# A change to a kernel

A Trainium2 kernel in raw Bass. Each change is traced through the code before it is run; then its result is given, and at the end why.

## The inputs

From the reference program:

~~~python
D_MODEL = 1024
BATCH = 1
SEQ = 256
DEPTH = 2
CTX_LEN = 256
GRID_W = 64
N_EVEN = (DEPTH + 1) // 2
N_ODD = DEPTH // 2
EPS = 1e-6
CONV_W = 3
SSD_HEADS = 8
SSD_HEAD_DIM = 64
SSD_INNER = SSD_HEADS * SSD_HEAD_DIM
SSD_GROUPS = 2
SSD_STATE = 64
SSD_CHUNK = 128
SSD_CONV_DIM = SSD_INNER + 2 * SSD_GROUPS * SSD_STATE
ATT_Q_HEADS = 8
ATT_KV_HEADS = 2
ATT_HEAD_DIM = 64
ATT_BLOCK = 128
WINDOW = 128
ROPE_THETA = 10000.0
ML_HEADS = 8
ML_QK_DIM = 64
ML_V_DIM = 128
ML_CHUNK = 128
ML_INNER = ML_HEADS * ML_V_DIM
ML_QKV = 2 * ML_HEADS * ML_QK_DIM + ML_INNER
N_EXPERTS = 16
N_GROUPS = 4
TOPK_GROUP = 1
TOP_K = 2
D_EXPERT = 512
EVEN_SIZES = (SSD_INNER, SSD_CONV_DIM, 2 * SSD_HEADS, ATT_Q_HEADS * ATT_HEAD_DIM, ATT_KV_HEADS * ATT_HEAD_DIM, ATT_KV_HEADS * ATT_HEAD_DIM)
EVEN_IN = sum(EVEN_SIZES)
EVEN_MIX = SSD_INNER + ATT_Q_HEADS * ATT_HEAD_DIM
ODD_SIZES = (ML_QKV, ML_INNER, 2 * ML_HEADS, 2 * ML_HEADS)
ODD_IN = sum(ODD_SIZES)
~~~

The reference program's inputs, by name, type and shape:

~~~text
x: float32 [1, 256, 1024]
c: float32 [1, 1024]
ctx: float32 [1, 256, 1024]
c_ctx: float32 [1024]
router_w: float32 [1024, 16]
router_b: float32 [16]
norm_mix: float32 [2, 1024]
norm_ffn: float32 [2, 1024]
w_mod: float32 [2, 1024, 6144]
b_mod: float32 [2, 6144]
ev_w_in: float32 [1, 1024, 2064]
ev_conv_w: float32 [1, 3, 768]
ev_conv_b: float32 [1, 768]
ev_dt_bias: float32 [1, 2, 8]
ev_a_log: float32 [1, 2, 8]
ev_d_skip: float32 [1, 8]
ev_ssd_norm: float32 [1, 512]
ev_q_norm: float32 [1, 64]
ev_k_norm: float32 [1, 64]
ev_sink: float32 [1, 8]
ev_w_out: float32 [1, 1024, 1024]
od_w_in: float32 [1, 1024, 3104]
od_conv_w: float32 [1, 3, 2048]
od_conv_b: float32 [1, 2048]
od_igate_b: float32 [1, 2, 8]
od_fgate_b: float32 [1, 2, 8]
od_head_norm: float32 [1, 1024]
od_w_out: float32 [1, 1024, 1024]
moe_w1: float32 [2, 16, 1024, 512]
moe_w3: float32 [2, 16, 1024, 512]
moe_w2: float32 [2, 16, 512, 1024]
~~~

## The kernel

This version passes the check below. Parts that the changes do not touch are left out, as marked.

~~~python
import concourse.bass as bass
from concourse import mybir
from concourse.alu_op_type import AluOpType as ALU
import numpy as np
F32 = mybir.dt.float32
BF16 = mybir.dt.bfloat16
U32 = mybir.dt.uint32
ACT = mybir.ActivationFunctionType
AX = mybir.AxisListType
P = 128
D = 1024
KD = D // P
NT = 4
TOK = NT * P
STREAM = 256
# ... lines 16 to 26 left out
DV = 128
VA = DV + 1
E = 16
FE = 512
KF = FE // P
RMAX = TOK // P
NCOL = RMAX * E
NSLOT = 4
MSLOT = 8
ARENA_SLOTS = range(2, 6)
# ... lines 37 to 41 left out
def hybrid_program(nc, x, c, ctx, c_ctx, router_w, router_b, norm_mix, norm_ffn, w_mod, b_mod,
# ... lines 43 to 47 left out
    def S(name):
        if name not in sems:
            sems[name] = nc.alloc_semaphore(name)
        return sems[name]
# ... lines 52 to 57 left out
    def sb(name, shape, dt=F32):
        return nc.alloc_sbuf_tensor(name, shape, dt)
    ring = sb("ring", [P, NSLOT, 4096])
    xres = sb("xres", [P, NT, D])
    cf = sb("cf", [P, const_f.shape[1]])
    cb = sb("cb", [P, const_b.shape[1]], BF16)
    colsa = sb("colsa", [P, 72])
    colsb = sb("colsb", [P, 64])
    spad = sb("spad", [P, KD, 32])
    bcol = sb("bcol", [P, 4, 2 * MODC])
# ... lines 68 to 74 stand in the diff
    ssdn = sb("ssdn", [P, SSD_IN])
    qkw = sb("qkw", [P, 10, 64])
    hnorm = sb("hnorm", [P, D])
    stat = sb("stat", [P, 64])
# ... lines 79 to 93 stand in the diff
    edesc = cf[:, 144:160]
    tokid = cf[:, 160:164]
# ... lines 96 to 107 stand in the diff
    arena = sb("arena", [P, AREA])
    def view(at, shape, dt=F32):
        n = int(np.prod(shape))
        assert at + n <= AREA, (at + n, AREA)
        v = arena[:, at:at + n]
        names = "abcd"[:len(shape)]
        if len(shape) == 1:
            return v
        return v.rearrange(f"p ({' '.join(names)}) -> p {' '.join(names)}", **dict(zip(names, shape)))
# ... lines 117 to 140 left out
    qT = view(4096, [4, TOK])
    kT2 = view(6144, [2, TOK])
    kdup = view(7168, [NT, 4, 64])
    ptb = [view(16384 + 2048 * i, [4, 2, 2, P]) for i in range(2)]
# ... lines 145 to 154 stand in the diff
    def cols(w, a, b):
        return w[:, a:b].rearrange("(k p) n -> p k n", p=P), (b - a) * KD
# ... lines 157 to 171 left out
    def slot(i, n, k=KD):
        return ring[:, i % NSLOT, 0:k * n].rearrange("p (k n) -> p k n", k=k)
# ... lines 174 to 180 stand in the diff
        if e == 0:
            return int(kind == "w3")
# ... lines 183 to 193 left out
    pe_more, act_more, dve_more, pool_more, sp_more = (counter() for _ in range(5))
    pe, act, dve, pool, sp = nc.tensor, nc.scalar, nc.vector, nc.gpsimd, nc.sync
    def dve_step(ins):
        ins.then_inc(S("dve_step"), 1)
        dve.wait_ge(*dve_more("dve_step"))
    def act_step(ins):
        ins.then_inc(S("act_step"), 1)
        act.wait_ge(*act_more("act_step"))
    def pool_step(ins):
        ins.then_inc(S("pool_step"), 1)
        pool.wait_ge(*pool_more("pool_step"))
# ... lines 205 to 213 left out
    PARAMS = [
# ... lines 215 to 219 left out
    ]
    PARAMS += [
# ... lines 222 to 228 stand in the diff
        (ssdn[:, :], ev_ssd_norm[0].partition_broadcast(P)),
        (qkw[:, 0, :], ev_q_norm[0].partition_broadcast(P)),
        (qkw[:, 8, :], ev_k_norm[0].partition_broadcast(P)),
        (hnorm[:, :], od_head_norm[0].partition_broadcast(P)),
# ... lines 233 to 238 left out
    PARAMS_IN = 16 * len(PARAMS)
    def act_setup():
        act.wait_ge(*act_more("cols_ready"))
        act.activation(stat2[:, 0, 0:16], colsa[:, 32:48], ACT.Exp, scale=-1.0).then_inc(S("c_exp"), 1)
    def act_setup_rest():
        act.wait_ge(S("params"), PARAMS_IN)
        act.activation(rowpar[:, 4:5], rowpar[:, 1:2], ACT.Exp).then_inc(S("c_exp"), 1)
    def pe_setup():
        pe.wait_ge(S("first_params"), 16 * len(FIRST_PARAMS))
        pe.transpose(psum[:, 0, 0:16], rc[0:16, :], ident[0:16, 0:16]).then_inc(S("cols_full"), 1)
    def pe_setup_rest():
        pe.wait_ge(S("params"), PARAMS_IN)
# ... lines 251 to 253 left out
        for b in range(4):
            mm = pe.transpose(psum[:, 5, P + 2 * MODC * b:P + 2 * MODC * (b + 1)], brow[0:2 * MODC, P * b:P * b + P],
                              ident[0:2 * MODC, 0:2 * MODC])
# ... lines 257 to 262 stand in the diff
        dve.wait_ge(*dve_more("cols_ready"))
        dve.wait_ge(*dve_more("c_exp"))
# ... lines 265 to 298 left out
    def act_mod(m):
        act.wait_ge(*act_more("mod_full"))
        if m > 0:
            act.wait_ge(*act_more("modcol_full"))
        act.activation(modrow[:], bank(7), ACT.Copy).then_inc(S("modrow_ready"), 1)
# ... lines 304 to 332 left out
    def act_rstd(n):
        v, y = stat2[:, 0, 0:n], stat2[:, 1, 0:n]
        act.wait_ge(*act_more("var_ready"))
# ... lines 336 to 359 left out
    def act_evac_ht(l, which, tiles, k):
        act.wait_ge(*act_more("ht_full", 1 if k == 0 else 2))
        for dst, src, a, b in ht_halves(l, which, tiles, k):
# ... lines 363 to 397 left out
    def pe_in_even():
        done, at = [], None
        for i, (kind, b, who) in enumerate(IN_EVEN):
# ... lines 401 to 403 left out
            bk = i % 6
            pos = EV0 + {"xbc": b // 4, "dt": 1, "kv": 2, "q": 3, "z": 4}[kind]
            if pos != at:
                weights_here(pos)
                at = pos
# ... lines 409 to 424 left out
        for i, (kind, b, who) in enumerate(IN_EVEN):
# ... lines 426 to 438 left out
    def act_conv():
        for b in range(6):
            act.wait_ge(*act_more("conv_ready"))
            act.activation(xbcT[:, b, :], xbcT[:, b, :], ACT.Silu).then_inc(S("conv_done"), 1)
    def dve_conv(dst, src, wcol, bcol):
        dst = dst.rearrange("p (s n) -> p s n", s=src.shape[1])
# ... lines 445 to 498 left out
    def act_log1p_exp(e):
        act.wait_ge(*act_more("row_dve"))
        act.activation(e, e, ACT.Exp, scale=-1.0).then_inc(S("row_act"), 1)
    def act_log1p_ln(w):
        act.wait_ge(*act_more("row_dve"))
        act.activation(w, w, ACT.Ln).then_inc(S("row_act"), 1)
    def rows(a, q):
# ... lines 506 to 533 left out
    def act_ssd_rows():
# ... lines 535 to 537 left out
        act.wait_ge(*act_more("row_dve"))
# ... lines 539 to 569 left out
    def act_ssd_prepare():
        act.wait_ge(S("qk_normed"), 1)
        for t in range(NT):
            act.wait_ge(*act_more("pre_full"))
            act.activation(xs[:, t, :], bank(t), ACT.Copy).then_inc(S("xs_ready"), 1)
        act.wait_ge(*act_more("pre_full", 6))
        act.activation(eb.rearrange("p s r -> p (s r)"), bank(3, 4 * ROWS), ACT.Copy).then_inc(S("xs_ready"), 1)
# ... lines 577 to 650 left out
    def act_ssd():
        for i in range(8):
            for g in range(2):
                act.wait_ge(*act_more("arg_ready"))
# ... lines 655 to 657 left out
    def dve_ssd():
        for i, (st, d) in enumerate(SSD_ITER):
# ... lines 660 to 665 left out
            if st < 3:
                dve.wait_ge(*dve_more("state_full"))
                for g in range(2):
                    a = slice(64 * g, 64 * g + 64)
                    v = sbd[d][a, 256 * g:256 * g + 256]
                    col = DIR1 * d + 4 * g
# ... lines 672 to 702 left out
    def act_ssd_out():
        for t in range(NT):
            act.wait_ge(*act_more("yz_ready"))
# ... lines 706 to 854 left out
    def act_grow(streams, rows):
        for s in streams:
            for half in range(2):
                act.wait_ge(*act_more("grow_full"))
                act.activation(rows[s][:, 512 * half:512 * half + 512], bank(6 + half), ACT.Copy).then_inc(S("grow_done"), 1)
# ... lines 860 to 923 left out
    def pe_in_odd():
# ... lines 925 to 928 left out
        def transposes(j):
            kind, b = IN_ODD[j]
            pe.wait_ge(S("conv_done"), 6 + j + 1)
            bk = 4 + j % 2
# ... lines 933 to 938 left out
        at = None
        for j, (kind, b) in enumerate(IN_ODD):
            bk = (j + 2) % 4
# ... lines 942 to 946 left out
            if pos != at:
                weights_here(pos)
                at = pos
# ... lines 950 to 971 left out
    def act_in_odd():
        act_log1p_exp(rows(sqo, 2))
        act.wait_ge(*act_more("raw_cleared"))
        act_more("in_full", EVEN_FILLS + 2)
        def silu(j):
            kind, b = IN_ODD[j]
            v = accv[:, j % 4, :] if kind == "v" else (qTo if kind == "q" else kTo)[:, b, :]
            act.wait_ge(*act_more("conv_ready"))
            act.activation(v, v, ACT.Silu).then_inc(S("conv_done"), 1)
        for j, (kind, b) in enumerate(IN_ODD):
# ... lines 982 to 985 left out
            act.wait_ge(*act_more("in_full"))
            if j >= 4:
                act.wait_ge(S("conv_ready"), 6 + j - 3)
            bk = (j + 2) % 4
            if kind == "q":
                act.activation(rawo[:, j % 4, 1, 1:STREAM + 1], bank(bk, STREAM), ACT.Copy).then_inc(S("raw_ready"), 1)
# ... lines 992 to 997 left out
        for n in range(4):
            act.wait_ge(*act_more("in_full"))
            act.activation(og[:, n % 2, 512 * (n // 2):512 * (n // 2) + 512], bank((18 + n) % 4), ACT.Tanh, scale=0.5
                           ).then_inc(S("og_done"), 1)
    def dve_in_odd():
# ... lines 1003 to 1014 left out
        def tok(j):
# ... lines 1016 to 1018 left out
            dst = ktok[:, :, P * b:P * b + P] if kind == "k" else vaug[:, :, b, 0:DV]
            dve.tensor_copy(dst, src).then_inc(S("tok_done"), 1)
        for j, (kind, b) in enumerate(IN_ODD):
# ... lines 1022 to 1043 left out
    def dve_od_rows():
# ... lines 1045 to 1072 left out
        for q in (b, w4, d5):
            last = dve.memset(q[:, 0:STREAM], 0.0)
            dve_step(last) if q is not d5 else last.then_inc(S("row_dve"), 1)
# ... lines 1076 to 1081 left out
    def act_od_rows():
        v, f, b, w4, d5 = (rows(sqo, q) for q in range(5))
        act.wait_ge(*act_more("row_dve"))
# ... lines 1085 to 1087 left out
        act.activation(w4, w4, ACT.Exp, scale=-1.0)
        act.activation(d5, d5, ACT.Exp)
        act.activation(SPA[:, 0:3], SPA[:, 0:3], ACT.Exp).then_inc(S("row_act"), 1)
    def pe_ml_prepare():
# ... lines 1092 to 1102 left out
        for n in range(4):
            t, odd = n // 2, n % 2
# ... lines 1105 to 1189 left out
    def dve_ml():
# ... lines 1191 to 1208 left out
        for i, (st, d) in enumerate(SSD_ITER):
            t = tile_of(st, d)
            if st >= 2:
# ... lines 1212 to 1230 left out
                dst = hacc[:, t - 2, :] if d == first_dir(t) else num
# ... lines 1232 to 1251 left out
    def act_ml():
        for i in range(4):
            for g in range(2):
                act.wait_ge(*act_more("arg_ready"))
# ... lines 1256 to 1275 left out
    def act_ml_out():
        for t in OUT_ORDER:
            act_rstd(H)
            for half in range(2):
                act.wait_ge(*act_more("cat_full"))
                act.activation(catT[:, 4 * half:4 * half + 4, P * (t + 2):P * (t + 3)], bank(2 * t + half).rearrange("p (b n) -> p b n", b=4),
                               ACT.Copy).then_inc(S("cat_act"), 1)
    def rtv(at, shape):
# ... lines 1284 to 1293 stand in the diff
        mm.then_inc(S("score4_full"), 1)
        pe.wait_ge(*pe_more("srow_ready"))
# ... lines 1296 to 1314 left out
        mm.then_inc(S("pos_full"), 1)
# ... lines 1316 to 1323 stand in the diff
        act.wait_ge(*act_more("score4_full"))
        act.wait_ge(S("modcol_full"), 2 * MODC)
        act.activation(modrow[:, 0:n], bank(4, n), ACT.Copy).then_inc(S("srow_ready"), 1)
        act.wait_ge(*act_more("neg_ready"))
        v = rtv(0, [NT, E])[:, 0:len(tiles), :]
        act.activation(v, v, ACT.Exp, scale=-1.0).then_inc(S("sig_exp"), 1)
        for i, t in enumerate(tiles):
            act.wait_ge(*act_more("back_full"))
            act.activation(htok[:, t, :].rearrange("p (b n) -> p b n", b=2), psum[:, 2 * (i % 2):2 * (i % 2) + 2, :], ACT.Copy
# ... lines 1333 to 1345 stand in the diff
        mx, mn, c23 = (rtv(448 + 32 * j, [NT, 4, 2])[:, 0:n] for j in range(3))
# ... lines 1347 to 1353 stand in the diff
        dve.tensor_reduce(sc, bank(5, P * n).rearrange("p (t g r) -> p t r g", t=n, g=4)[:, :, 0:E, :], AX.X, ALU.add
# ... lines 1355 to 1382 left out
        dve.tensor_tensor(maskb[:, 0:n, :], oh1, oh2, ALU.add).then_inc(S("mask_ready"), 1)
# ... lines 1384 to 1391 stand in the diff
            dve_step(dve.tensor_tensor(t16, pos, oh, ALU.mult))
            dve_step(dve.tensor_reduce(p1[:, :, j:j + 1], t16, AX.X, ALU.add))
            dve.tensor_tensor(slot1[:, j, 0:n, :], bc(iotab.unsqueeze(1), n, P), bc(p1[:, :, j:j + 1], n, P), ALU.is_equal
                              ).then_inc(S("dve_step" if j == 0 else "slot1_ready"), 1)
            if j == 0:
# ... lines 1397 to 1406 stand in the diff
        dve_step(dve.scalar_tensor_tensor(p1, q1, -float(P), p1, ALU.mult, ALU.add))
# ... lines 1408 to 1415 stand in the diff
            dve_step(dve.tensor_reduce(one[:, :, j:j + 1], t16, AX.X, ALU.add))
        dve_step(dve.tensor_tensor(s1, one[:, :, 0:1], one[:, :, 1:2], ALU.add))
        dve_step(dve.reciprocal(s1, s1))
# ... lines 1419 to 1428 stand in the diff
        pool.wait_ge(S("hstored"), 16 * (NT * l + n))
    def pool_table(l, tiles):
# ... lines 1431 to 1444 stand in the diff
    def expert_weights(l, kind, e):
        w, landed, n = home(l, load_of(kind, e))
        pe.wait_ge(landed, n)
# ... lines 1448 to 1463 stand in the diff
    def either(eng, l, e, full, narrow):
        with eng.If(long_list(eng, l, e)):
            full(l, e)
# ... lines 1467 to 1496 stand in the diff
        w = expert_weights(l, "w2", e)
# ... lines 1498 to 1511 left out
    def pe_moe(l):
# ... lines 1513 to 1612 stand in the diff
            sp.wait_ge(*wait)
        sp.dma_start(dst, src).then_inc(S(f"w_ready{pos % NSLOT}"), 16)
# ... lines 1615 to 1618 left out
    EXPERT_USES = [(kind, sem) for kind, sem in (("w1", "h1_full"), ("w3", "h3_full"), ("w2", "y_full"))]
    def used_by_moe(l):
        at = {}
        for e in range(E):
            for kind, sem in EXPERT_USES:
                at[load_of(kind, e)] = (sem, E * l + e + 1)
# ... lines 1625 to 1641 left out
    def sp_before(l):
        if l == 0:
            for dst, src in FIRST_PARAMS:
                sp.dma_start(dst, src).then_inc(S("first_params"), 16)
        srcs, base = (before0, 0) if l == 0 else (before1, OD0)
        for i, (src, _) in enumerate(srcs):
            sp_load(base + i, src, free_wait(base + i))
            if l == 0 and i == 2:
                for dst, src in TOKENS:
                    sp.dma_start(dst, src).then_inc(S("tokens_in"), 16)
            if l == 0 and i == NSLOT - 1:
                sp.wait_ge(S("zeroed"), 1)
                for dst, src in PARAMS:
                    sp.dma_start(dst, src).then_inc(S("params"), 16)
    def sp_moe(l):
        order = sorted((load_of(kind, e), kind, e) for kind in ("w1", "w3", "w2") for e in range(E))
        for i, kind, e in order:
            src = expert_src(l, kind, e)
            dst, landed, _ = home(l, i)
            free = arena_free(l, i) if i % MSLOT in ARENA_SLOTS else free_wait(ring_pos(l, i))
            sp.wait_ge(*free)
            sp.dma_start(dst.rearrange("p (k n) -> p k n", k=src.shape[1]), src).then_inc(landed, 16)
    def extra_rounds(eng, l, tiles, body, ahead=None):
        eng.wait_ge(S("rows_ready"), l + 1)
        longest = eng.value_load(flag[0:1, l:l + 1], min_val=0, max_val=TOK)
# ... lines 1667 to 1673 left out
    def extra(l, name):
        return S(f"extra_{name}{l}")
    XPOS = [MOE_BASE[l] + IN_RING for l in range(2)]
    def sp_extra(l, tiles):
        def ahead():
            sp.wait_ge(S("y_full"), E * (l + 1))
        def body(r, e, n):
            sp.wait_ge(S("rows_ready"), l + 1)
            sp.wait_ge(extra(l, "turn"), n + 1)
            for i, kind in enumerate(("w1", "w3", "w2")):
                src = expert_src(l, kind, e)
                dst = ring[:, (XPOS[l] + i) % NSLOT, :].rearrange("p (k n) -> p k n", k=src.shape[1])
                sp.dma_start(dst, src).then_inc(extra(l, "w"), 16)
            sp.wait_ge(S("rows_ready"), l + 1)
            sp.wait_ge(extra(l, "y"), n + 1)
        extra_rounds(sp, l, tiles, body, ahead)
# ... lines 1690 to 1710 stand in the diff
            for j in range(2):
                w = slot(XPOS[l] + j, 512)
                for k in range(KD):
                    mm = pe.matmul(bank(j), xT[0][:, k, :], w[:, k, :], start=k == 0, stop=k == KD - 1)
# ... lines 1715 to 1721 stand in the diff
            for half in range(2):
                for k in range(KF):
                    mm = pe.matmul(bank(2 + half), aT[0][:, k, :], w[:, k, 512 * half:512 * half + 512], start=k == 0, stop=k == KF - 1)
            mm.then_inc(extra(l, "y"), 1)
        extra_rounds(pe, l, tiles, body, lambda: pe_drained(l))
# ... lines 1727 to 1746 stand in the diff
            dve.tensor_copy(yb[0][:, 0:512], bank(2))
            dve.tensor_copy(yb[0][:, 512:1024], bank(3)).then_inc(extra(l, "yout"), 1)
        extra_rounds(dve, l, tiles, body)
    def ybuf(j, i):
        return view(9216 + 1024 * (2 * i + j), [D])
# ... lines 1752 to 1781 stand in the diff
            last = i == len(tiles) - 1
# ... lines 1783 to 1792 left out
    with nc.Block() as block:
        @block.sync
        def _(eng):
# ... lines 1796 to 1801 left out
            for i, t in enumerate(LAT):
                sp.wait_ge(S("comb_done"), NT + i + 1)
                sp.dma_start(out[0, P * i:P * i + P, :], xres[:, t, :]).then_inc(S("stored"), 16)
            sp.wait_ge(S("stored"), 32)
# ... lines 1806 to 1824 left out
        def _(eng):
# ... lines 1826 to 1833 left out
            act.wait_ge(*act_more("raw_cleared"))
# ... lines 1835 to 1909 left out
        def _(eng):
# ... lines 1911 to 1939 left out
            pe_extra(1, LAT)
# ... lines 1941 to 1947 stand in the diff
    f[:, 160:164] = np.arange(P)[:, None] + P * np.arange(NT)
# ... lines 1949 to 1952 left out
    ang = np.concatenate([(pos // 64)[:, None] * inv, (pos // 64)[:, None] * inv,
                          (pos % 64)[:, None] * inv, (pos % 64)[:, None] * inv], axis=1).astype(np.float32)
    cos, sin = np.cos(ang), np.sin(ang)
    sin[:, 0:16] *= -1
# ... lines 1957 to 1966 stand in the diff
    b[:, 2 * P:3 * P] = i[:, None] < i[None, :]
    b[:, 384:896] = np.tile(np.where(i[:, None] > i[None, :], NEG, 0.0), (1, 4))
    b[:, 896:1408] = np.tile(np.where(i[:, None] < i[None, :], NEG, 0.0), (1, 4))
# ... lines 1970 to 1993 left out
~~~

## The check

Each version is built for the chip and then run in the instruction-level simulator with its race detector on. The run must end, and the outputs must be finite and agree with the reference within bounds. A version can fail by a data race, a semaphore race, a deadlock, NaN or inf, wrong values, a read of memory that it has not written, or a refusal by the build. The simulator fills memory that was never written with NaN and refuses most reads of bytes that still belong to an earlier tile.

## Change 1, to the kernel above

~~~diff
--- before.py
+++ after.py
@@ -68,7 +68,6 @@
     modrow = sb("modrow", [P, 512])
     mcol = sb("mcol", [P, 2, 48, 2])
     acol = sb("acol", [P, 2, 2, 2, KD])
-    rw = sb("rw", [P, KD, E])
     rbias = sb("rbias", [P, E])
     rowpar = sb("rowpar", [ROWS, 8])
     brd = sb("brd", [P, 8 + 8])
@@ -79,15 +78,16 @@
     stat2 = sb("stat2", [P, 3, 64])
     zrow = sb("zrow", [P, NCOL], U32)
     idx = sb("idx", [P, NCOL], U32)
-    idxg = sb("idxg", [P, 1], U32)
+    idxg = sb("idxg", [P, 2], U32)
+    idxl = sb("idxl", [P, 6, E], U32)
     flag = sb("flag", [1, 2], U32)
     cnts = sb("cnts", [1, 2 * (E + 1)], U32)
     rt = sb("rt", [P, 816])
     rw32 = sb("rw32", [P, KD, 32])
     tok32 = sb("tok32", [P, NT], U32)
+    pair32 = sb("pair32", [P, 2, NT], U32)
     maskb = sb("maskb", [P, NT, E], BF16)
     gatew = sb("gatew", [P, NT, 2])
-    rowy = sb("rowy", [P, NT, 2], U32)
     rowi = sb("rowi", [P, NT, 2], U32)
     ident = cf[:, 0:P]
     eiota = cf[:, 128:144]
@@ -96,12 +96,14 @@
     ones = cf[:, 164:164 + P]
     cosb = cf[:, 292:292 + 128].rearrange("p (t n) -> p t n", t=2)
     sinb = cf[:, 420:420 + 128].rearrange("p (t n) -> p t n", t=2)
+    listsum = cf[0:3 * E, 548:596].rearrange("p (l e) -> p l e", l=3)
+    listadd = cf[:, 596:602]
     identb = cb[:, 0:P]
     onesb = cb[:, P:2 * P]
     upper = cb[:, 2 * P:3 * P]
     decmask = [cb[:, 384 + 512 * d:384 + 512 * (d + 1)] for d in range(2)]
     iotab = cb[:, 2432:2432 + P]
-    tokparts = cb[:, 2560:2560 + 2 * NT].rearrange("p (t a) -> p t a", t=NT)
+    tokparts = cb[:, 2560:2560 + 6 * NT].rearrange("p (j t a) -> p j t a", j=2, t=NT)
     attmask = [cb[:, 1408 + 512 * i:1408 + 512 * (i + 1)] for i in range(2)]
     room = (nc.sbuf_bytes_remaining() if callable(nc.sbuf_bytes_remaining) else nc.sbuf_bytes_remaining) // 4
     AREA = room - 64
@@ -145,10 +147,10 @@
     pbuf = [view(20480 + 512 * i, [TOK]) for i in range(3)]
     att = view(23296, [4, NT * H])
     slot1 = view(8192, [512]).bitcast(BF16).rearrange("p (j t s) -> p j t s", j=2, t=NT)
-    tokat = view(8704, [128]).bitcast(BF16).rearrange("p (j t a e) -> p j t a e", j=2, t=NT, a=2)
+    tokat = view(8704, [192]).bitcast(BF16).rearrange("p (j t a e) -> p j t a e", j=2, t=NT, a=3)
     hdram = [nc.dram_tensor(f"hdram{l}", [n, D], F32, kind="Internal").ap() for l, n in enumerate((TOK, STREAM))]
-    ydram = [nc.dram_tensor(f"ydram{l}", [n * E, D], F32, kind="Internal").ap() for l, n in enumerate((TOK, STREAM))]
-    table = [nc.dram_tensor(f"table{l}", [NCOL * P, 1], U32, kind="Internal").ap() for l in range(2)]
+    ydram = [nc.dram_tensor(f"ydram{l}", [2 * n, D], F32, kind="Internal").ap() for l, n in enumerate((TOK, STREAM))]
+    table = [[nc.dram_tensor(f"table{l}{a}", [NCOL * P, 1], U32, kind="Internal").ap() for a in "xy"] for l in range(2)]
     psum = nc.alloc_psum_tensor("psum", [P, 8, 512], F32)
     def bank(b, n=512):
         return psum[:, b, 0:n]
@@ -174,7 +176,9 @@
     def expert_src(l, kind, e):
         w = {"w1": moe_w1, "w3": moe_w3, "w2": moe_w2}[kind][l]
         we = w[e] if isinstance(e, int) else w[bass.ds(e, 1)].rearrange("a d n -> (a d) n")
-        return we.rearrange("(k p) n -> p k n", p=P)
+        if kind == "w2":
+            return we.rearrange("(g p k) n -> p g (k n)", g=2, p=P)
+        return we.rearrange("(p k) n -> p k n", p=P)
     def load_of(kind, e):
         if kind == "w2":
             return 3 * E - 1 if e == E - 1 else 3 * e + 4
@@ -222,7 +226,7 @@
         (r1[0:16, :], norm_mix.rearrange("l (b n) -> (l b) n", n=P)),
         (r1[16:32, :], norm_ffn.rearrange("l (b n) -> (l b) n", n=P)),
         (brow[0:2 * MODC, :], b_mod.rearrange("l (c n) -> (l c) n", n=512)),
-        (rw[:, :, :], router_w.rearrange("(k p) e -> p k e", p=P)),
+        (rw32[:, :, 0:E], router_w.rearrange("(k p) e -> p k e", p=P)),
         (rbias[:, :], router_b.partition_broadcast(P)),
         (brd[:, 0:8], ev_d_skip[0].partition_broadcast(P)),
         (brd[:, 8:16], ev_sink[0].partition_broadcast(P)),
@@ -257,6 +261,7 @@
         mm.then_inc(S("cols_full"), 1)
     def dve_setup():
         dve_step(dve.memset(spad[:], 0.0))
+        dve_step(dve.memset(rw32[:], 0.0))
         dve.memset(rowpar[:], 0.0).then_inc(S("zeroed"), 1)
         dve.wait_ge(*dve_more("cols_full"))
         dve.tensor_copy(colsa[:, 32:48], psum[:, 0, 0:16]).then_inc(S("cols_ready"), 1)
@@ -1284,10 +1289,13 @@
         n = int(np.prod(shape))
         names = "abcd"[:len(shape)]
         return rt[:, at:at + n].rearrange(f"p ({' '.join(names)}) -> p {' '.join(names)}", **dict(zip(names, shape)))
+    HALF = P // 2
+    lrow = view(0, [6, P])[0:3 * E]
+    NOWHERE = 1e6
     def pe_router(l, tiles):
         n = P * len(tiles)
         c0 = P * tiles[0]
-        pe.wait_ge(S("zeroed"), 2)
+        pe.wait_ge(S("params"), PARAMS_IN)
         for k in range(KD):
             j = 32 * (k % 4)
             mm = pe.matmul(psum[j:j + 32, 4, 0:n], rw32[:, k, :], hT[:, k, c0:c0 + n], start=k < 4, stop=k >= 4)
@@ -1316,8 +1324,12 @@
         pe.wait_ge(*pe_more("slot1_ready"))
         for j in range(2):
             for i in range(len(tiles)):
-                mm = pe.matmul(psum[:, 7, 0:2 * E], slot1[:, j, i, :], tokat[:, j, i, :, :].rearrange("p a e -> p (a e)"),
+                mm = pe.matmul(psum[0:3 * E, 7, 0:P], tokat[:, j, i, :, :].rearrange("p a e -> p (a e)"), slot1[:, j, i, :],
                                start=j == 0 and i == 0, stop=j == 1 and i == len(tiles) - 1)
+        mm.then_inc(S("table_full"), 1)
+        pe.wait_ge(*pe_more("lrow_ready", 2))
+        for g in range(6):
+            mm = pe.matmul(psum[:, 7, P + E * g:P + E * (g + 1)], lrow[:, g, :], listsum[:, max(0, g - 3), :], start=True, stop=True)
         mm.then_inc(S("table_full"), 1)
     def act_router(l, tiles):
         n = P * len(tiles)
@@ -1333,13 +1345,16 @@
                            ).then_inc(S("back_act"), 1)
             act.wait_ge(*act_more("back_act"))
             act.dma_start(hdram[l][P * i:P * i + P, :], htok[:, t, :]).then_inc(S("hstored"), 16)
+        act.wait_ge(S("table_full"), 2 * l + 1)
+        act.activation(lrow[:, 4, :], psum[0:3 * E, 7, 0:P], ACT.Copy)
+        act.activation(lrow[:, 5, :].rearrange("p (h n) -> p h n", h=2),
+                       psum[0:3 * E, 7, 0:HALF].unsqueeze(1).broadcast_to([3 * E, 2, HALF]), ACT.Copy).then_inc(S("lrow_ready"), 1)
     def dve_router_setup():
-        dve_step(dve.memset(rw32[:], 0.0))
-        dve.wait_ge(S("params"), PARAMS_IN)
         dve_step(dve.tensor_copy(tok32[:], tokid))
+        for j in range(2):
+            dve_step(dve.tensor_scalar(pair32[:, j, :], tokid, 2.0, 2.0 + j, ALU.mult, ALU.add))
         dve_step(dve.memset(zrow[:], 0))
-        dve_step(dve.memset(cnts[:], 0))
-        dve.tensor_copy(rw32[:, :, 0:E], rw[:]).then_inc(S("zeroed"), 1)
+        dve.memset(cnts[:], 0).then_inc(S("zeroed"), 1)
     def dve_router(l, tiles):
         n = len(tiles)
         sc, bi, mb, oh1, oh2, t16, u16 = (rtv(64 * j, [NT, E])[:, 0:n] for j in range(7))
@@ -1347,7 +1362,7 @@
         gs, eq, gsel = (rtv(544 + 16 * j, [NT, 4])[:, 0:n] for j in range(3))
         one, p1, e1, q1, r1_ = (rtv(600 + 8 * j, [NT, 2])[:, 0:n] for j in range(5))
         s1, s2, big = (rtv(640 + 8 * j, [NT, 1])[:, 0:n] for j in range(3))
-        cmax = rtv(800, [1])
+        cmax = rtv(808, [1])
         def bc(v, *shape):
             return v.broadcast_to([P, *shape])
         dve.wait_ge(*dve_more("scol_full"))
@@ -1384,8 +1399,8 @@
         for j, oh in enumerate((oh1, oh2)):
             dve_step(dve.tensor_tensor(t16, bc(eiota.unsqueeze(1), n, E), oh, ALU.mult))
             dve_step(dve.tensor_reduce(e1[:, :, j:j + 1], t16, AX.X, ALU.add))
-            for a in range(2):
-                dve_step(dve.tensor_tensor(tokat[:, j, 0:n, a, :], oh, bc(tokparts[:, 0:n, a:a + 1], n, E), ALU.mult))
+            dve_step(dve.tensor_tensor(tokat[:, j, 0:n], oh.unsqueeze(2).broadcast_to([P, n, 3, E]),
+                                       tokparts[:, j, 0:n].unsqueeze(3).broadcast_to([P, n, 3, E]), ALU.mult))
         dve.wait_ge(*dve_more("pos_full"))
         pos = psum[:, 6, 0:E * n].rearrange("p (t e) -> p t e", t=n)
         for j, oh in enumerate((oh1, oh2)):
@@ -1397,10 +1412,16 @@
                 dve.wait_ge(*dve_more("dve_step"))
         dve_step(dve.tensor_copy(cnts[0:1, (E + 1) * l:(E + 1) * l + E], psum[0:1, 6, E * NT:E * NT + E]))
         dve_step(dve.tensor_reduce(cmax, psum[:, 6, E * NT:E * NT + E], AX.X, ALU.max))
-        dve_step(dve.memset(idx[:, E:E + 1], 0))
         dve.wait_ge(*dve_more("table_full"))
-        dve_step(dve.tensor_copy(rt[:, 704:704 + 2 * E], psum[:, 7, 0:2 * E]))
-        dve.tensor_tensor(idx[:, 0:E], rt[:, 704:704 + E], rt[:, 704 + E:704 + 2 * E], ALU.add).then_inc(S("idx_in"), 1)
+        dve.tensor_copy(lrow[:, 0:4, :].rearrange("p g (a i) -> p g a i", a=4),
+                        psum[0:3 * E, 7, 0:P].rearrange("p (g i) -> p g i", g=4).unsqueeze(2).broadcast_to([3 * E, 4, 4, 32])
+                        ).then_inc(S("lrow_ready"), 1)
+        dve.wait_ge(*dve_more("table_full"))
+        lists = psum[:, 7, P:P + 6 * E].rearrange("p (l e) -> p l e", l=6)
+        fix = rtv(704, [6, E])
+        dve_step(dve.tensor_scalar(fix, lists, 0.0, NOWHERE, ALU.is_equal, ALU.mult))
+        dve_step(dve.tensor_tensor(fix, fix, listadd.unsqueeze(2).broadcast_to([P, 6, E]), ALU.add))
+        dve.tensor_tensor(idxl[:], fix, lists, ALU.add).then_inc(S("idx_in"), 1)
         dve_step(dve.tensor_scalar(q1, p1, float(P), None, ALU.is_ge))
         for r in range(2, RMAX):
             dve_step(dve.scalar_tensor_tensor(q1, p1, float(P * r), q1, ALU.is_ge, ALU.add))
@@ -1408,8 +1429,6 @@
         dve_step(dve.scalar_tensor_tensor(q1, q1, float(E), e1, ALU.mult, ALU.add))
         dve_step(dve.scalar_tensor_tensor(r1_, p1, float(NCOL), q1, ALU.mult, ALU.add))
         dve_step(dve.tensor_copy(rowi[:, 0:n, :], r1_))
-        dve_step(dve.scalar_tensor_tensor(r1_, q1, float(P), p1, ALU.mult, ALU.add))
-        dve_step(dve.tensor_copy(rowy[:, 0:n, :], r1_))
         dve.tensor_copy(flag[:, l:l + 1], cmax[0:1, :]).then_inc(S("rows_ready"), 1)
         for j, oh in enumerate((oh1, oh2)):
             dve_step(dve.tensor_tensor(t16, sc, oh, ALU.mult))
@@ -1419,10 +1438,8 @@
         dve_step(dve.tensor_tensor(gatew[:, 0:n, :], one, bc(s1, n, 2), ALU.mult))
     def pool_zero(l):
         pool.wait_ge(S("zeroed"), 2)
-        pool.dma_start(table[l].rearrange("(p n) a -> p (n a)", p=P), zrow[:]).then_inc(S("dram_zeroed"), 16)
-        pool.wait_ge(S("params"), PARAMS_IN)
-        rest = ydram[l][0:E * P, :].rearrange("(e h r) n -> h r e n", e=E, h=2)[1]
-        pool.dma_start(rest, hnorm[0:HALF, :].unsqueeze(1).broadcast_to([HALF, E, D])).then_inc(S("dram_zeroed"), 16)
+        for t in table[l]:
+            pool.dma_start(t.rearrange("(p n) a -> p (n a)", p=P), zrow[:]).then_inc(S("dram_zeroed"), 16)
     def pool_dispatch(l, tiles):
         n = len(tiles)
         pool.wait_ge(S("dram_zeroed"), 32 * (l + 1))
@@ -1431,14 +1448,23 @@
         n = len(tiles)
         for i in range(n):
             for j in range(2):
-                pool.indirect_dma_start(table[l], bass.IndirectOffsetOnAxis(ap=rowi[:, i, j:j + 1], axis=0),
-                                        tok32[:, i:i + 1], None).then_inc(S(f"scattered{l}"), 16)
-        pool.wait_ge(S(f"scattered{l}"), 32 * n)
-        pool.dma_start(idx[:], table[l].rearrange("(p n) a -> p (n a)", p=P)).then_inc(S(f"scattered{l}"), 16)
-        pool.wait_ge(S(f"scattered{l}"), 32 * n + 16)
-    xg = [view(1024 * i, [D]) for i in range(2)]
-    xT = [view(2048 + 1024 * i, [KD, P]) for i in range(2)]
-    sil = [view(4096 + 512 * i, [FE]) for i in range(2)]
+                for t, v in ((table[l][0], tok32[:, i:i + 1]), (table[l][1], pair32[:, j, i:i + 1])):
+                    pool.indirect_dma_start(t, bass.IndirectOffsetOnAxis(ap=rowi[:, i, j:j + 1], axis=0), v, None
+                                            ).then_inc(S(f"scattered{l}"), 16)
+        pool.wait_ge(S(f"scattered{l}"), 64 * n)
+        for t, v in zip(table[l], (idx[:], idy)):
+            pool.dma_start(v, t.rearrange("(p n) a -> p (n a)", p=P)).then_inc(S(f"scattered{l}"), 16)
+        pool.wait_ge(S(f"scattered{l}"), 64 * n + 32)
+        pool_step(pool.tensor_copy(idyf, idy))
+        pool_step(pool.tensor_scalar(idyt, idyf, 0.0, NOWHERE, ALU.is_equal, ALU.mult))
+        pool_step(pool.tensor_scalar(idyf, idyf, -2.0, None, ALU.add))
+        pool_step(pool.tensor_tensor(idyf, idyf, idyt, ALU.add))
+        pool_step(pool.tensor_copy(idy, idyf))
+    idy = rt[:, 0:NCOL].bitcast(U32)
+    idyf, idyt = rt[:, 64:64 + NCOL], rt[:, 128:128 + NCOL]
+    NX = 3
+    xq = [view(1024 * i, [D]) for i in range(NX)]
+    xT = [view(3072 + 1024 * i, [KD, P]) for i in range(2)]
     ah = [view(5120 + 512 * i, [FE]) for i in range(2)]
     aT = [view(6144 + 512 * i, [KF, P]) for i in range(2)]
     yb = [view(7168 + 1024 * i, [D]) for i in range(2)]
@@ -1448,16 +1474,9 @@
         return w.rearrange("p (k n) -> p k n", k=KD if kind != "w2" else KF)
     def half_count(l, e):
         return 16 * (E // 2 * l + e // 2 + 1)
-    def pe_xt(l, e):
-        b = e % 2
-        pe.wait_ge(S(f"gathered{b}"), half_count(l, e))
-        if e > 0:
-            pe.wait_ge(S("xt_act"), E * l + e)
-            pe.wait_ge(S("xt_dve"), E * l + e)
-        for k in range(KD):
-            mm = pe.transpose(psum[:, 4 + k // 4, P * (k % 4):P * (k % 4) + P], xg[b][:, P * k:P * k + P], ident)
-        mm.then_inc(S("xt_full"), 1)
-    HALF = P // 2
+    def gathered(l, e):
+        in_layer = len(range(e % NX, E, NX))
+        return S(f"gathered{e % NX}"), 64 * (in_layer * l + e // NX + 1)
     def long_list(eng, l, e):
         i = (E + 1) * l + e
         return eng.value_load(cnts[0:1, i:i + 1], min_val=0, max_val=TOK) > HALF
@@ -1467,30 +1486,34 @@
         with eng.Else():
             narrow(l, e)
         eng.end_ifs()
+    def hbank(e, j):
+        return 4 * (e % 2) + j
     def pe_h(l, e, narrow=False):
         b = e % 2
         for j, (kind, done, free) in enumerate((("w1", "h1_full", "sil_done"), ("w3", "h3_full", "a_done"))):
             w = expert_weights(l, kind, e)
             if j == 0:
-                pe.wait_ge(S("xt_act"), E * l + e + 1)
-                pe.wait_ge(S("xt_dve"), E * l + e + 1)
-            if e > 0:
-                pe.wait_ge(S(free), E * l + e)
+                pe.wait_ge(S("xt_done"), E * l + e + 1)
+            if e > 1:
+                pe.wait_ge(S(free), E * l + e - 1)
             for k in range(KD):
                 if narrow:
                     for g in range(2):
-                        mm = pe.matmul(psum[64 * g:64 * g + 64, j, 0:256], xT[b][:, k, 0:64], w[:, k, 256 * g:256 * g + 256],
+                        mm = pe.matmul(psum[64 * g:64 * g + 64, hbank(e, j), 0:256], xT[b][:, k, 0:64], w[:, k, 256 * g:256 * g + 256],
                                        start=k == 0, stop=k == KD - 1)
                 else:
-                    mm = pe.matmul(bank(j), xT[b][:, k, :], w[:, k, :], start=k == 0, stop=k == KD - 1)
+                    mm = pe.matmul(bank(hbank(e, j)), xT[b][:, k, :], w[:, k, :], start=k == 0, stop=k == KD - 1)
             mm.then_inc(S(done), 1)
+    def ah_block(v, k, narrow):
+        g, odd = (0, k) if narrow else (k // 2, k % 2)
+        return v[:, 256 * g:256 * g + 256].rearrange("p (n k) -> p k n", k=2)[:, odd, :]
     def pe_at(l, e, narrow=False):
         b = e % 2
         pe.wait_ge(S("a_done"), E * l + e + 1)
         if e > 0:
             pe.wait_ge(S("at_done"), E * l + e)
         for k in range(2 if narrow else KF):
-            mm = pe.transpose(psum[:, 6, P * k:P * k + P], ah[b][:, P * k:P * k + P], ident)
+            mm = pe.transpose(psum[:, 6, P * k:P * k + P], ah_block(ah[b], k, narrow), ident)
         mm.then_inc(S("at_full"), 1)
     def pe_y(l, e, narrow=False):
         b = e % 2
@@ -1513,100 +1536,89 @@
         def both(stage, e):
             either(pe, l, e, stage, lambda l, e: stage(l, e, narrow=True))
         pe.wait_ge(S("rows_ready"), l + 1)
-        pe_xt(l, 0)
         for e in range(E):
             both(pe_h, e)
             if e > 0:
                 both(pe_y, e - 1)
-            if e < E - 1:
-                pe_xt(l, e + 1)
             both(pe_at, e)
         both(pe_y, E - 1)
     def flat(v):
         return v.rearrange("p k n -> p (k n)")
     def act_moe(l):
-        def xt(e):
-            act.wait_ge(S("xt_full"), E * l + e + 1)
-            if e >= 2:
-                act.wait_ge(S("h3_full"), E * l + e - 1)
-            act.activation(flat(xT[e % 2][:, 0:4, :]), bank(4), ACT.Copy).then_inc(S("xt_act"), 1)
         def y(e):
             act.wait_ge(S("y_full"), E * l + e + 1)
             if e >= 2:
-                act.wait_ge(S(f"ystored{e % 2}"), 2 * half_count(l, e - 2))
+                act.wait_ge(S(f"ystored{e % 2}"), half_count(l, e - 2))
             act.activation(yb[e % 2][:, 0:512], bank(2), ACT.Copy).then_inc(S("y_act"), 1)
-        xt(0)
         for e in range(E):
             act.wait_ge(S("h1_full"), E * l + e + 1)
             if e >= 2:
-                act.wait_ge(S("a_done"), E * l + e - 1)
-            act.activation(sil[e % 2], bank(0), ACT.Silu).then_inc(S("sil_done"), 1)
+                act.wait_ge(S("at_full"), E * l + e - 1)
+            act.activation(ah[e % 2], bank(hbank(e, 0)), ACT.Silu).then_inc(S("sil_done"), 1)
             if e > 0:
                 y(e - 1)
-            if e < E - 1:
-                xt(e + 1)
         y(E - 1)
     def dve_moe(l):
         def xt(e):
-            dve.wait_ge(S("xt_full"), E * l + e + 1)
+            dve.wait_ge(*gathered(l, e))
             if e >= 2:
                 dve.wait_ge(S("h3_full"), E * l + e - 1)
-            dve.tensor_copy(flat(xT[e % 2][:, 4:8, :]), bank(5)).then_inc(S("xt_dve"), 1)
+            dve.transpose(xT[e % 2].rearrange("p k (g i) -> p g k i", g=4),
+                          xq[e % NX].rearrange("p (g j k) -> p g k j", g=4, k=KD)).then_inc(S("xt_done"), 1)
         def y(e):
             dve.wait_ge(S("y_full"), E * l + e + 1)
             if e >= 2:
-                dve.wait_ge(S(f"ystored{e % 2}"), 2 * half_count(l, e - 2))
+                dve.wait_ge(S(f"ystored{e % 2}"), half_count(l, e - 2))
             dve.tensor_copy(yb[e % 2][:, 512:1024], bank(3)).then_inc(S("y_dve"), 1)
         xt(0)
+        xt(1)
         for e in range(E):
             b = e % 2
             dve.wait_ge(S("sil_done"), E * l + e + 1)
             dve.wait_ge(S("h3_full"), E * l + e + 1)
-            if e >= 2:
-                dve.wait_ge(S("at_full"), E * l + e - 1)
-            dve.tensor_tensor(ah[b], sil[b], bank(1), ALU.mult).then_inc(S("a_done"), 1)
+            dve.tensor_tensor(ah[b], ah[b], bank(hbank(e, 1)), ALU.mult).then_inc(S("a_done"), 1)
+            if e < E - 2:
+                xt(e + 2)
             if e > 0:
                 y(e - 1)
-            if e < E - 1:
-                xt(e + 1)
             dve.wait_ge(S("at_full"), E * l + e + 1)
             if e >= 2:
                 dve.wait_ge(S("y_full"), E * l + e - 1)
             dve.tensor_copy(flat(aT[b]), bank(6)).then_inc(S("at_done"), 1)
         y(E - 1)
-    def gather_x(l, b, col, sem, free=None, n=P):
-        if free is not None:
-            name, v = free
-            v = v if isinstance(v, int) else pool.to_reg(v)
-        pool.wait_ge(S("idx_in"), l + 1)
-        if free is not None:
-            pool.wait_ge(name, v)
-        pool.indirect_dma_start(xg[b][0:n, :], None, hdram[l], bass.IndirectOffsetOnAxis(ap=col[0:n, :], axis=0)
-                                ).then_inc(S(sem), 16)
+    def xrows(l):
+        return hdram[l].rearrange("t (a n) -> (t a) n", a=4)
+    def yhalves(l):
+        return ydram[l].rearrange("r (h n) -> (r h) n", h=2)
+    def scatter_y(l, rows, src, col):
+        return pool.indirect_dma_start(rows, bass.IndirectOffsetOnAxis(ap=col, axis=0), src, None,
+                                       bounds_check=rows.shape[0] - 1, oob_is_err=False)
     def pool_moe(l):
-        gather_x(l, 0, idx[:, 0:1], "gathered0")
-        def y_store(l, e, n=P):
+        def x(e):
+            if e >= NX:
+                pool.wait_ge(S("xt_done"), E * l + e - NX + 1)
+            for g in range(4):
+                pool.indirect_dma_start(xq[e % NX][:, 256 * g:256 * g + 256], None, xrows(l),
+                                        bass.IndirectOffsetOnAxis(ap=idxl[:, g, e:e + 1], axis=0),
+                                        bounds_check=xrows(l).shape[0] - 1, oob_is_err=False
+                                        ).then_inc(S(f"gathered{e % NX}"), 16)
+        def y_store(l, e, narrow=False):
             pool.wait_ge(S("y_act"), E * l + e + 1)
             pool.wait_ge(S("y_dve"), E * l + e + 1)
-            dst = ydram[l][e * P:e * P + n, :]
-            src = yb[e % 2]
-            if n == HALF:
-                for h in range(2):
-                    pool.dma_start(dst[:, 512 * h:512 * h + 512], src[64 * h:64 * h + 64, 0:512]
-                                   ).then_inc(S(f"ystored{e % 2}"), 16)
+            if narrow:
+                dma = scatter_y(l, yhalves(l), yb[e % 2][:, 0:512], idxl[:, 5, e:e + 1])
             else:
-                for h in range(2):
-                    pool.dma_start(dst[:, 512 * h:512 * h + 512], src[:, 512 * h:512 * h + 512]
-                                   ).then_inc(S(f"ystored{e % 2}"), 16)
-        def x(l, e, n=P):
-            free = (S("xt_full"), E * l + e - 1) if e > 1 else None
-            gather_x(l, e % 2, idx[:, e:e + 1], f"gathered{e % 2}", free, n=n)
+                dma = scatter_y(l, ydram[l], yb[e % 2], idxl[:, 4, e:e + 1])
+            dma.then_inc(S(f"ystored{e % 2}"), 16)
+        pool.wait_ge(S("idx_in"), l + 1)
+        for e in range(2 + NX):
+            x(e)
         for e in range(E):
-            if e < E - 1:
-                either(pool, l, e + 1, x, lambda l, e: x(l, e, HALF))
+            if e + 2 + NX < E:
+                x(e + 2 + NX)
             if e > 0:
-                either(pool, l, e - 1, y_store, lambda l, e: y_store(l, e, HALF))
-        either(pool, l, E - 1, y_store, lambda l, e: y_store(l, e, HALF))
+                either(pool, l, e - 1, y_store, lambda l, e: y_store(l, e, narrow=True))
+        either(pool, l, E - 1, y_store, lambda l, e: y_store(l, e, narrow=True))
     def sp_load(pos, src, wait=None):
         dst = ring[:, pos % NSLOT, 0:src.shape[1] * src.shape[2]].rearrange("p (k n) -> p k n", k=src.shape[1])
         if wait is not None:
@@ -1690,21 +1702,24 @@
     def pool_extra(l, tiles):
         def ahead():
             for b in range(2):
-                pool.wait_ge(S(f"ystored{b}"), 2 * 16 * 8 * (l + 1))
-                pool.wait_ge(S(f"gathered{b}"), 16 * 8 * (l + 1))
+                pool.wait_ge(S(f"ystored{b}"), 16 * 8 * (l + 1))
             pool_table(l, tiles)
         def body(r, e, n):
-            pool.tensor_copy(idxg[:, 0:1], idx[:, bass.ds(r * E + e, 1)]).then_inc(extra(l, "turn"), 1)
-            gather_x(l, 0, idxg[:, 0:1], f"extra_gathered{l}", (extra(l, "turn"), n + 1))
+            pool.tensor_copy(idxg[:, 0:1], idx[:, bass.ds(r * E + e, 1)])
+            pool.tensor_copy(idxg[:, 1:2], idy[:, bass.ds(r * E + e, 1)]).then_inc(extra(l, "turn"), 1)
+            pool.wait_ge(extra(l, "turn"), pool.to_reg(n + 1))
+            pool.indirect_dma_start(xq[0], None, hdram[l], bass.IndirectOffsetOnAxis(ap=idxg[:, 0:1], axis=0)
+                                    ).then_inc(extra(l, "gathered"), 16)
             pool.wait_ge(extra(l, "yout"), n + 1)
-            pool.dma_start(ydram[l][bass.ds((r * E + e) * P, P), :], yb[0]).then_inc(extra(l, "stored"), 16)
+            scatter_y(l, ydram[l], yb[0], idxg[:, 1:2]).then_inc(extra(l, "stored"), 16)
             pool.wait_ge(extra(l, "stored"), n * 16 + 16)
         extra_rounds(pool, l, tiles, body, ahead)
     def pe_extra(l, tiles):
         def body(r, e, n):
             pe.wait_ge(extra(l, "gathered"), n * 16 + 16)
             for k in range(KD):
-                mm = pe.transpose(psum[:, 4 + k // 4, P * (k % 4):P * (k % 4) + P], xg[0][:, P * k:P * k + P], ident)
+                mm = pe.transpose(psum[:, 4 + k // 4, P * (k % 4):P * (k % 4) + P],
+                                  xq[0].rearrange("p (n k) -> p k n", k=KD)[:, k, :], ident)
             mm.then_inc(extra(l, "xt"), 1)
             pe.wait_ge(extra(l, "w"), n * 48 + 48)
             pe.wait_ge(extra(l, "xtout"), n + 1)
@@ -1715,7 +1730,7 @@
             mm.then_inc(extra(l, "h"), 1)
             pe.wait_ge(extra(l, "a"), n + 1)
             for k in range(KF):
-                mm = pe.transpose(psum[:, 6, P * k:P * k + P], ah[0][:, P * k:P * k + P], ident)
+                mm = pe.transpose(psum[:, 6, P * k:P * k + P], ah_block(ah[0], k, False), ident)
             mm.then_inc(extra(l, "at"), 1)
             pe.wait_ge(extra(l, "atout"), n + 1)
             w = slot(XPOS[l] + 2, D, KF)
@@ -1727,20 +1742,18 @@
     def pe_drained(l):
         pe.wait_ge(S("y_act"), E * (l + 1))
         pe.wait_ge(S("y_dve"), E * (l + 1))
-        pe.wait_ge(S("xt_act"), E * (l + 1))
-        pe.wait_ge(S("xt_dve"), E * (l + 1))
     def act_extra(l, tiles):
         def body(r, e, n):
             act.wait_ge(extra(l, "xt"), n + 1)
             act.activation(flat(xT[0][:, 0:4, :]), bank(4), ACT.Copy)
             act.activation(flat(xT[0][:, 4:8, :]), bank(5), ACT.Copy).then_inc(extra(l, "xtout"), 1)
             act.wait_ge(extra(l, "h"), n + 1)
-            act.activation(sil[0], bank(0), ACT.Silu).then_inc(extra(l, "sil"), 1)
+            act.activation(ah[0], bank(0), ACT.Silu).then_inc(extra(l, "sil"), 1)
         extra_rounds(act, l, tiles, body)
     def dve_extra(l, tiles):
         def body(r, e, n):
             dve.wait_ge(extra(l, "sil"), n + 1)
-            dve.tensor_tensor(ah[0], sil[0], bank(1), ALU.mult).then_inc(extra(l, "a"), 1)
+            dve.tensor_tensor(ah[0], ah[0], bank(1), ALU.mult).then_inc(extra(l, "a"), 1)
             dve.wait_ge(extra(l, "at"), n + 1)
             dve.tensor_copy(flat(aT[0]), bank(6)).then_inc(extra(l, "atout"), 1)
             dve.wait_ge(extra(l, "y"), n + 1)
@@ -1752,30 +1765,22 @@
     COMB = [0, NT]
     def pool_combine(l, tiles):
         for b in range(2):
-            pool.wait_ge(S(f"ystored{b}"), 2 * 16 * 8 * (l + 1))
-        longest = pool.value_load(flag[0:1, l:l + 1], min_val=0, max_val=TOK)
-        with pool.If(longest > P):
-            pool_gather_y(l, tiles, ydram[l])
-        with pool.Else():
-            pool_gather_y(l, tiles, ydram[l][0:E * P, :])
-        pool.end_ifs()
-    def pool_gather_y(l, tiles, src):
+            pool.wait_ge(S(f"ystored{b}"), 16 * 8 * (l + 1))
         for i in range(len(tiles)):
-            for j in range(2):
-                pool.indirect_dma_start(ybuf(j, i), None, src, bass.IndirectOffsetOnAxis(ap=rowy[:, i, j:j + 1], axis=0)
-                                        ).then_inc(S(f"yback{i}"), 16)
+            pool.dma_start(view(9216 + 2048 * i, [2 * D]), ydram[l].rearrange("(t p j) n -> t p (j n)", p=P, j=2)[i]
+                           ).then_inc(S(f"yback{i}"), 16)
     def pool_combine_add(tiles):
         for i, t in enumerate(tiles[:-1]):
             pool.wait_ge(*pool_more("y_gated"))
             pool.tensor_tensor(xres[:, t, :], xres[:, t, :], ybuf(0, i), ALU.add).then_inc(S("comb_done"), 1)
     def act_combine(l, tiles):
         for i in range(len(tiles)):
-            act.wait_ge(*act_more(f"yback{i}", 32))
+            act.wait_ge(*act_more(f"yback{i}", 16))
             act.activation(ybuf(0, i), ybuf(0, i), ACT.Copy, scale=gatew[:, i, 0:1]).then_inc(S("y1_scaled"), 1)
     def dve_combine(l, tiles):
         dve.wait_ge(S("grow_done"), GROW_AFTER[l][1])
         for i, t in enumerate(tiles):
-            dve.wait_ge(*dve_more(f"yback{i}", 32))
+            dve.wait_ge(*dve_more(f"yback{i}", 16))
             dve.wait_ge(*dve_more("y1_scaled"))
             y = ybuf(0, i)
             dve_step(dve.scalar_tensor_tensor(y, ybuf(1, i), gatew[:, i, 1:2], y, ALU.mult, ALU.add))
@@ -1941,7 +1946,7 @@
             pe_grow(1, 1, (0,))
     return len(sems)
 def constants():
-    f = np.zeros((P, 548), np.float32)
+    f = np.zeros((P, 602), np.float32)
     f[:, 0:P] = np.eye(P)
     f[:, 128:144] = np.arange(E)
     f[:, 144:160] = E - np.arange(E)
@@ -1957,10 +1962,19 @@
     sin[:, 32:48] *= -1
     f[:, 292:420] = cos.reshape(2, P, 64).transpose(1, 0, 2).reshape(P, 128)
     f[:, 420:548] = sin.reshape(2, P, 64).transpose(1, 0, 2).reshape(P, 128)
-    b = np.zeros((P, 2560 + 2 * NT), np.float32)
+    for l, (token, choice) in enumerate(((4, 0), (2, 1), (4, 2))):
+        for part, scale in enumerate((token, token, choice)):
+            f[E * part:E * (part + 1), 548 + E * l:548 + E * (l + 1)] = scale * np.eye(E)
+    f[:, 596:600] = (np.arange(P) // 32 - 4)[:, None]
+    f[:, 600] = -2
+    f[:, 601] = np.arange(P) // 64 - 4
+    b = np.zeros((P, 2560 + 6 * NT), np.float32)
     b[:, 2432:2560] = np.arange(P)
-    b[:, 2560::2] = P * np.arange(NT)
-    b[:, 2561::2] = np.arange(P)[:, None]
+    for j in range(2):
+        at = 2560 + 3 * NT * j
+        b[:, at:at + 3 * NT:3] = P * np.arange(NT)
+        b[:, at + 1:at + 3 * NT:3] = np.arange(P)[:, None] + 1
+        b[:, at + 2:at + 3 * NT:3] = j
     i = np.arange(P)
     b[:, 0:P] = np.eye(P)
     b[:, P:2 * P] = 1.0
~~~

### Trace

1. Hunks in order.
- `rw` goes; `idxg` becomes 2 wide; `idxl [P,6,E]` and `pair32` are added; `rowy` goes.
- `listsum` and `listadd` are cut from a wider `cf`; `tokparts` becomes 6*NT wide; `tokat` becomes 192 words.
- `ydram` becomes `[2n, D]`; `table` becomes a pair per layer.
- w1/w3 rows are split `(p k)`, w2 rows `(g p k)`.
- The `router_w` DMA lands in `rw32`, whose memset moves to `dve_setup`.
- `pe_router`, `act_router` and `dve_router` gain `lrow`, a second `table_full`, and bank 7 columns 128:224.
- The pool table, scatter and gather code is rewritten with bounds checks.
- The MoE loop has three `xq` buffers, a DVE transpose, in-place `ah`, and banks 0/1 or 4/5 through `hbank`.
- Extra rounds and combine follow the new layout; the constants grow.

2. Who writes `rw32` before PE reads it? `dve_setup` steps `memset(rw32[:])` before the `rowpar` memset that raises `zeroed` to 1. SP issues PARAMS only after `sp.wait_ge(S("zeroed"), 1)`, and `pe_router` waits `PARAMS_IN`. Memset, DMA and read form a chain.

3. `dve_router_setup` lost its params wait and reads `tokid` from `cf`. `pe_setup` uses `ident`, also in `cf`, after only `first_params`, and DVE has waited for that transpose through `cols_full`. The left-out FIRST_PARAMS list should hold `cf`. The second `zeroed` increment comes after `tok32`, `pair32` and `zrow` are stepped, so `pool_zero` is safe. It issues two DMAs per layer, which matches `32 * (l + 1)`.

4. Sizes. `tokat` holds 2*4*3*16 = 384 bf16, or 192 words, and ends at 8896, below 9216. `fix` covers 704:800 and `cmax` is at 808 of 816. Constants: 548 + 48 + 6 = 602. Net SBUF growth is a few dozen words per partition; the total cannot be formed from the printed lines.

5. List values. For token 128t+p, the three parts are 128t, p+1 and j, all exact in bf16. The matmul gives psum[0:48, 7, slot]. `listsum` 0 gives 4(tok+1), 1 gives 2(tok+1)+j, and 2 gives 4(tok+1)+2j. After `listadd` (p//32-4, -2, p//64-4) the indices are 4tok+a, 2tok+j and 4tok+2j+h. They match `xrows`, `ydram` and `yhalves`. An empty slot sums to 0 and gets 1e6, which the bounds check drops.

6. Transpose layout. Column 32a+i of `lrow[:, g, :]` names slot 32g+i, so xq[32a+i, 256g+8j+k] = x[slot 32g+i, 256a+8j+k]. The 32x32 block transpose puts it at xT[32a+j, k, 32g+i]. The weight row is 8(32a+j)+k = 256a+8j+k, the same. The Trainium skill gives the DVE transpose as 32x32 blocks, which is exactly what is used; both patterns have three free dimensions.

7. w2 row is 256g+2p+k. `ah_block` for full lists takes columns 256g+2n+odd into block 2g+odd, which agrees. Narrow: partition half g holds columns 256g onward, and blocks k=0,1 give 256g+2n+k. The old narrow form also paired `aT` block k, half g, with weight block 2g+k; the `pe_y` body is partly left out, but its indexing need not change.

8. `lrow` at arena 0:768. Writers: ACT groups 4 and 5, DVE groups 0 to 3, each after the first `table_full` (2l+1). PE waits for both through `pe_more("lrow_ready", 2)`. ACT's first copy has no increment, but the ACT queue is strict FIFO and the second copy carries it. `xq[0]` overwrites the area only after `idx_in`, which follows PE's second `table_full`. The earlier owner of words 0:768 is left out; PE's routing and back transposes appear to precede the table matmul.

9. Bank 7: ACT and DVE both read psum[0:48, 7, 0:128] after the same `table_full`, with nothing between them. The Trainium skill's PSUM page counts even read against read in one bank and quadrant as a collision on silicon. The bytes are not written meanwhile: PE's next write waits for both. Memory contents are therefore ordered; the exposure is only to a checker that flags two reads. This stays open as the main risk.

10. PE then writes columns 128:224 of bank 7 with `start=True` six times. The zero region clears only bits, and no group is open, so no sum is lost. DVE reads after the second `table_full`.

11. MoE first trips, l=0. Pool issues x(0), x(1), x(2); x(3) waits `xt_done` 1 and x(4) waits 2. DVE xt(0) waits `gathered0` ≥ 64 and xt(1) `gathered1` ≥ 64. PE e=0 uses banks 0/1, e=1 banks 4/5 (router readers are finished by `rows_ready`), and e=2 waits `sil_done` ≥ 1 and `a_done` ≥ 1. DVE after a(0) does xt(2), raising `xt_done` to 3 and freeing x(5). At e=1 xt(3) precedes y(0), and x(6) waits for `xt_done` 4. No cycle.

12. Middle and last. xt(8) waits `h3_full` ≥ 7, so expert 6 has left xT[0]. ACT's silu for e=8 waits `at_full` ≥ 7, so ah[0] is free. e=15: `gathered0` target is 64*6 = 384; the slot counts 6, 5, 5 also fit the layer 1 base. Four DMAs share one semaphore only within one buffer generation, and the wait takes the full count.

13. Rows skipped by the bounds check keep old arena bytes. Do those reach an output? Each slot is its own matmul column and then its own row; its scatter index is also out of range. Only never-written bytes could show as NaN on the way; this region has been reused by earlier phases as far as the printed lines suggest.

14. `pool_table` now calls `pool_step` inside the extra-round path. If layer 0 skips that path and a later unconditional `pool_step` exists, its wait would be too high. No such later call is printed, and layer 1's own calls lie in its own extra path, needing more than 128 of 256 tokens on one expert. `rt` reuse there is ordered by `ystored` after `y_dve`.

15. Combine: every row 2tok+j is scattered once, in the first 128 slots or in an extra round. `yback` gets one DMA, 16, matching both waits. The view at 9216+2048i spans `ybuf(0, i)` and `ybuf(1, i)`.

16. Weighing. The index algebra, buffer rotation and counts close. Open items are the two-reader access of bank 7, stale gathered rows, and the counter in the conditional path, none shown to fail. The riskiest new access is PE's read of `lrow` written by two engines, closed by `pe.wait_ge(*pe_more("lrow_ready", 2))`. The forecast is a pass, with a bank conflict as the chief alternative.

Verdict before the run: it passes the check (chance of passing: 66 in 100).

### Result

The version failed with a data race.

~~~text
PsumBankConflict: PSUM bank conflict (core 0): Activation READ(psum) and the earlier DVE READ(psum) both use PSUM bank 7, partitions 0-31, and nothing orders them: the earlier instruction is DVE instruction #518 and engine Activation is only synchronized with DVE instructions through #515.
Prior Instruction I-3951 : DVE TensorCopy wait:S[table_full]>=1 out=[dt.float32@arena_set:[[25616, 48], [1, 512]]] in=[dt.float32@psum_set+3584:[[4096, 48], [32, 4], [0, 4], [1, 32]]]  update:S[lrow_ready]++1
Current Instruction I-2432 : ACT Activation wait:S[table_full]>=1 out=[dt.float32@arena_set+512:[[25616, 48], [1, 128]]] in=[dt.float32@psum_set+3584:[[4096, 48], [1, 128]], 0, 1, 0] func=ActivationFunctionType.Copy 
~~~

## Trying a fix

Step 9 found this fault: DVE #518 fills `lrow` groups 0 to 3 and ACT I-2432 fills group 4, both from bank 7 after `table_full` 1. ACT knows DVE only through #515. Its copies must wait for DVE's `lrow_ready` increment, number 2l+1.

~~~diff
--- before.py
+++ after.py
@@ -1347,4 +1347,5 @@
             act.dma_start(hdram[l][P * i:P * i + P, :], htok[:, t, :]).then_inc(S("hstored"), 16)
         act.wait_ge(S("table_full"), 2 * l + 1)
+        act.wait_ge(S("lrow_ready"), 2 * l + 1)
         act.activation(lrow[:, 4, :], psum[0:3 * E, 7, 0:P], ACT.Copy)
         act.activation(lrow[:, 5, :].rearrange("p (h n) -> p h n", h=2),
~~~

DVE raises `lrow_ready` to 2l+1 when its read has finished; ACT then reads and its second copy raises 2l+2, for which PE waits. ACT's increment follows the wait, so the count cannot pass early. DVE waits for nothing from these copies, so no cycle forms. No space is added. The risk is a later fault hidden until now: stale gathered rows, the block transpose or the bounds-checked scatter. Chance of passing: 77 in 100.

The patched version passed the check.

The run confirms that ACT's wait on DVE's increment cures the conflict, though the patched version was not run on a chip. It gives up the overlap of ACT's copies with DVE's read. The order is not excessive: the two reads need one, and PE still waits for both. The try's "DVE waits for nothing from these copies" is not right: PE raises the second `table_full` only after ACT's second copy, and DVE waits for that. No cycle forms, because DVE reaches that wait only after the read that raises `lrow_ready` to 2l+1. Of the risks in the forecast, none showed; the extra-round path with `pool_step` is not proven for a run that takes it only in layer 1.

## Why change 1 failed

Two different engines must be kept apart per PSUM bank and 32-partition quadrant, reads against reads included; the Trainium skill's PSUM page states it. Before the change, DVE alone read the list sums of bank 7, so these lines needed no order between ACT and DVE.

A run on a chip could go wrong too: the page measured ScalarE-read against VectorE-read raising `PSUM_COLLISION`, and colliding readers mostly got wrong data. Whether the reads would overlap depends on when ACT and DVE each reach them.

The trace in hindsight. Step 9 found the exact pair and quoted the right rule, then went wrong: "Memory contents are therefore ordered; the exposure is only to a checker that flags two reads." It assumed that unchanged bytes make two reads safe, while the page it had just cited says that colliding readers mostly get wrong data. The check asks for an order, not for actual overlap in time, and the printed lines have no wait of either engine on the other between the shared increment and the reads. That settled the question as a failure. Step 16 instead listed it among items "none shown to fail" and forecast a pass.

Step 14's concern about `pool_step` in the conditional path stays open: the patched version leaves `pool_table` as it was, and its pass does not show the path sound when layer 0 skips it and layer 1 takes it. The recounts in steps 4, 11 and 12 hold.

To carry over. When a change makes two engines access one PSUM bank in the same 32-partition quadrant, look for an order between the accesses, by a wait of one engine on the other or through a third engine. If there is none, it is a conflict, even when neither writes.
